# FFN unit order and product order, token-major attention values with late normalisation, and a held first merge matmul in the RWKV inverse

A Trainium2 kernel in Tile, reviewed for correctness before it was run.

## The reference

~~~python
import jax, jax.numpy as jnp
from jax import lax
import numpy as np
D_MODEL = 1024
BATCH = 1
SEQ = 512
DEPTH = 2
HEAD_DIM = 64
D_FF = 2816
D_PLE = 256
ATTN_Q_HEADS = 8
ATTN_KV_HEADS = 2
ATTN_GROUP = ATTN_Q_HEADS // ATTN_KV_HEADS
WINDOW = 128
ROPE_THETA = 500000.0
ROPE_DIM = HEAD_DIM // 4
MLSTM_HEADS = 4
MLSTM_CHUNK = 64
MLSTM_CONV = 4
GATE_CAP = 15.0
RWKV_HEADS = 4
RWKV_W_RANK = 64
RWKV_A_RANK = 64
RWKV_G_RANK = 128
RWKV_GN_EPS = 64e-5
NORM_EPS = 1e-6
NEG_INF = -1e30
ATTN_W = ATTN_Q_HEADS * HEAD_DIM
KV_W = ATTN_KV_HEADS * HEAD_DIM
MLSTM_W = MLSTM_HEADS * HEAD_DIM
RWKV_W = RWKV_HEADS * HEAD_DIM
D_MIX = ATTN_W + MLSTM_W + RWKV_W
ATTN_COLS = ATTN_W + 2 * KV_W
MLSTM_COLS = 4 * MLSTM_W + 2 * MLSTM_HEADS
RWKV_COLS = 3 * RWKV_W + RWKV_W_RANK + RWKV_A_RANK + RWKV_G_RANK
D_IN = ATTN_COLS + MLSTM_COLS + RWKV_COLS
kernel_name = "hybrid_mlstm_swa_rwkv7_block"
def rms_norm(x, gain):
    xf = x.astype(jnp.float32)
    y = xf * lax.rsqrt(jnp.mean(xf * xf, axis=-1, keepdims=True) + NORM_EPS)
    return (y * gain.astype(jnp.float32)).astype(x.dtype)
def swiglu(x, w_in, w_out):
    gate, up = jnp.split(x @ w_in, 2, axis=-1)
    return (jax.nn.silu(gate) * up) @ w_out
def rope_tables(positions):
    inv_freq = ROPE_THETA ** (-jnp.arange(0, ROPE_DIM, 2, dtype=jnp.float32) / ROPE_DIM)
    ang = positions.astype(jnp.float32)[..., None] * inv_freq
    return jnp.cos(ang)[:, :, None, :], jnp.sin(ang)[:, :, None, :]
def partial_rope(x, cos, sin):
    half = ROPE_DIM // 2
    x1 = x[..., :half].astype(jnp.float32)
    x2 = x[..., half:ROPE_DIM].astype(jnp.float32)
    rot = jnp.concatenate([x1 * cos - x2 * sin, x2 * cos + x1 * sin], axis=-1).astype(x.dtype)
    return jnp.concatenate([rot, x[..., ROPE_DIM:]], axis=-1)
def sliding_window_gqa(q, k, v, sinks):
    B, S = q.shape[:2]
    nb = S // WINDOW
    qb = q.reshape(B, nb, WINDOW, ATTN_KV_HEADS, ATTN_GROUP, HEAD_DIM)
    def band_keys(t):
        tb = t.reshape(B, nb, WINDOW, ATTN_KV_HEADS, HEAD_DIM)
        prev = jnp.pad(tb[:, :-1], ((0, 0), (1, 0), (0, 0), (0, 0), (0, 0)))
        return jnp.concatenate([prev, tb], axis=2)
    kb, vb = band_keys(k), band_keys(v)
    scores = jnp.einsum('bnqhgd,bnkhd->bnhgqk', qb, kb).astype(jnp.float32) * (HEAD_DIM ** -0.5)
    qi = jnp.arange(WINDOW)[:, None]
    kj = jnp.arange(2 * WINDOW)[None, :]
    lag = qi + WINDOW - kj
    in_band = (lag >= 0) & (lag < WINDOW)
    blk = jnp.arange(nb)[:, None, None]
    valid = in_band[None] & ((blk > 0) | (kj >= WINDOW)[None])
    scores = jnp.where(valid[None, :, None, None], scores, NEG_INF)
    sink = jnp.broadcast_to(
        sinks.astype(jnp.float32).reshape(1, 1, ATTN_KV_HEADS, ATTN_GROUP, 1, 1),
        scores.shape[:-1] + (1,))
    probs = jax.nn.softmax(jnp.concatenate([scores, sink], axis=-1), axis=-1)[..., :-1]
    out = jnp.einsum('bnhgqk,bnkhd->bnqhgd', probs.astype(v.dtype), vb)
    return out.reshape(B, S, ATTN_W)
def causal_depthwise_conv(x, w):
    return lax.conv_general_dilated(
        x, w[:, None, :].astype(x.dtype), window_strides=(1,),
        padding=((w.shape[0] - 1, 0),), dimension_numbers=('NWC', 'WIO', 'NWC'),
        feature_group_count=x.shape[-1])
def mlstm_chunkwise(q, k, v, i_pre, f_pre):
    B, S, H, D = q.shape
    L = MLSTM_CHUNK
    nc = S // L
    def chunks(t):
        return jnp.moveaxis(t.reshape((B, nc, L, H) + t.shape[3:]), 3, 1)
    q = chunks(q * (D ** -0.5))
    k = chunks(k)
    v = chunks(v)
    ig = chunks(i_pre)
    g = jnp.cumsum(chunks(jax.nn.log_sigmoid(f_pre)), axis=-1)
    g_tot = g[..., -1]
    a = g_tot[..., None] - g + ig
    m_loc = jnp.max(a, axis=-1)
    w_loc = jnp.exp(a - m_loc[..., None])
    c_loc = jnp.einsum('bhcl,bhclv,bhclk->bhcvk', w_loc, v, k)
    n_loc = jnp.einsum('bhcl,bhclk->bhck', w_loc, k)
    def carry_state(state, xs):
        c, n, m = state
        gt, ml, cl, nl = xs
        m_new = jnp.maximum(gt + m, ml)
        s_old = jnp.exp(gt + m - m_new)
        s_loc = jnp.exp(ml - m_new)
        c_new = s_old[..., None, None] * c + s_loc[..., None, None] * cl
        n_new = s_old[..., None] * n + s_loc[..., None] * nl
        return (c_new, n_new, m_new), (c, n, m)
    init = (jnp.zeros((B, H, D, D), jnp.float32), jnp.zeros((B, H, D), jnp.float32),
            jnp.full((B, H), NEG_INF, jnp.float32))
    xs = tuple(jnp.moveaxis(t, 2, 0) for t in (g_tot, m_loc, c_loc, n_loc))
    _, (c_prev, n_prev, m_prev) = lax.scan(carry_state, init, xs)
    c_prev = jnp.moveaxis(c_prev, 0, 2)
    n_prev = jnp.moveaxis(n_prev, 0, 2)
    m_prev = jnp.moveaxis(m_prev, 0, 2)
    causal = jnp.tril(jnp.ones((L, L), dtype=bool))
    d_intra = jnp.where(causal, g[..., :, None] - g[..., None, :] + ig[..., None, :], NEG_INF)
    inter = g + m_prev[..., None]
    m_row = jnp.maximum(inter, jnp.max(d_intra, axis=-1))
    w_intra = jnp.exp(d_intra - m_row[..., None])
    w_inter = jnp.exp(inter - m_row)
    s = jnp.einsum('bhcld,bhcsd->bhcls', q, k) * w_intra
    num = (jnp.einsum('bhcls,bhcsv->bhclv', s, v)
           + w_inter[..., None] * jnp.einsum('bhcvk,bhclk->bhclv', c_prev, q))
    den = jnp.sum(s, axis=-1) + w_inter * jnp.einsum('bhck,bhclk->bhcl', n_prev, q)
    h = num / jnp.maximum(jnp.abs(den), jnp.exp(-m_row))[..., None]
    return jnp.moveaxis(h, 1, 3).reshape(B, S, H, D)
def rwkv7_scan(r, decay, k, v, a_vec, b_vec):
    B, S, H, D = r.shape
    def step(state, xs):
        r_t, w_t, k_t, v_t, a_t, b_t = xs
        sa = jnp.einsum('bhvk,bhk->bhv', state, a_t)
        state = (state * w_t[:, :, None, :] + sa[..., None] * b_t[:, :, None, :]
                 + v_t[..., None] * k_t[:, :, None, :])
        return state, jnp.einsum('bhvk,bhk->bhv', state, r_t)
    xs = tuple(jnp.moveaxis(t, 1, 0) for t in (r, decay, k, v, a_vec, b_vec))
    _, y = lax.scan(step, jnp.zeros((B, H, D, D), jnp.float32), xs)
    return jnp.moveaxis(y, 0, 1)
def rwkv7_time_mix(u, mu, w0, w_up, a0, a_up, g_up, k_k, k_a, r_k, ln_w, ln_b):
    f32 = jnp.float32
    B, S, _ = u.shape
    u = u.astype(f32)
    prev = jnp.pad(u[:, :-1], ((0, 0), (1, 0), (0, 0)))
    u = u + (prev - u) * mu.astype(f32)
    r, k, v, xw, xa, xg = jnp.split(
        u, [RWKV_W, 2 * RWKV_W, 3 * RWKV_W, 3 * RWKV_W + RWKV_W_RANK,
            3 * RWKV_W + RWKV_W_RANK + RWKV_A_RANK], axis=-1)
    log_w = -jax.nn.softplus(-(w0.astype(f32) + jnp.tanh(xw) @ w_up.astype(f32))) - 0.5
    decay = jnp.exp(-jnp.exp(log_w))
    a = jax.nn.sigmoid(a0.astype(f32) + xa @ a_up.astype(f32))
    g = jax.nn.sigmoid(xg) @ g_up.astype(f32)
    def heads(t):
        return t.reshape(B, S, RWKV_HEADS, HEAD_DIM)
    kk = heads(k * k_k.astype(f32))
    kk = kk * lax.rsqrt(jnp.maximum(jnp.sum(kk * kk, axis=-1, keepdims=True), 1e-24))
    k = k * (1.0 + (a - 1.0) * k_a.astype(f32))
    r_h, k_h, v_h, a_h = heads(r), heads(k), heads(v), heads(a)
    y = rwkv7_scan(r_h, heads(decay), k_h, v_h, -kk, kk * a_h)
    mean = jnp.mean(y, axis=-1, keepdims=True)
    var = jnp.mean(jnp.square(y - mean), axis=-1, keepdims=True)
    y = ((y - mean) * lax.rsqrt(var + RWKV_GN_EPS) * ln_w.astype(f32).reshape(RWKV_HEADS, HEAD_DIM)
         + ln_b.astype(f32).reshape(RWKV_HEADS, HEAD_DIM))
    y = y + jnp.sum(r_h * k_h * r_k.astype(f32), axis=-1, keepdims=True) * v_h
    return y.reshape(B, S, RWKV_W) * g
def token_mixing(h, cos, sin, w_in, attn_sinks, mlstm_conv, mlstm_i_bias, mlstm_f_bias, mlstm_norm,
                 rwkv_mu, rwkv_w0, rwkv_w_up, rwkv_a0, rwkv_a_up, rwkv_g_up, rwkv_k_k, rwkv_k_a,
                 rwkv_r_k, rwkv_ln_w, rwkv_ln_b, w_out):
    f32 = jnp.float32
    B, S, _ = h.shape
    proj = h @ w_in
    attn_p, mlstm_p, rwkv_p = jnp.split(proj, [ATTN_COLS, ATTN_COLS + MLSTM_COLS], axis=-1)
    q_at, k_at, v_at = jnp.split(attn_p, [ATTN_W, ATTN_W + KV_W], axis=-1)
    q_at = partial_rope(q_at.reshape(B, S, ATTN_Q_HEADS, HEAD_DIM), cos, sin)
    k_at = partial_rope(k_at.reshape(B, S, ATTN_KV_HEADS, HEAD_DIM), cos, sin)
    v_at = v_at.reshape(B, S, ATTN_KV_HEADS, HEAD_DIM)
    y_attn = sliding_window_gqa(q_at, k_at, v_at, attn_sinks)
    qk_m, v_m, o_m, i_m, f_m = jnp.split(
        mlstm_p, [2 * MLSTM_W, 3 * MLSTM_W, 4 * MLSTM_W, 4 * MLSTM_W + MLSTM_HEADS], axis=-1)
    qk_m = jax.nn.silu(causal_depthwise_conv(qk_m, mlstm_conv))
    q_m, k_m = jnp.split(qk_m, 2, axis=-1)
    def m_heads(t):
        return t.astype(f32).reshape(B, S, MLSTM_HEADS, HEAD_DIM)
    i_pre = GATE_CAP * jnp.tanh((i_m.astype(f32) + mlstm_i_bias.astype(f32)) / GATE_CAP)
    f_pre = GATE_CAP * jnp.tanh((f_m.astype(f32) + mlstm_f_bias.astype(f32)) / GATE_CAP)
    h_m = mlstm_chunkwise(m_heads(q_m), m_heads(k_m), m_heads(v_m), i_pre, f_pre)
    h_m = (h_m * lax.rsqrt(jnp.mean(h_m * h_m, axis=-1, keepdims=True) + NORM_EPS)
           * mlstm_norm.astype(f32).reshape(MLSTM_HEADS, HEAD_DIM))
    y_mlstm = jax.nn.sigmoid(o_m.astype(f32)) * h_m.reshape(B, S, MLSTM_W)
    y_rwkv = rwkv7_time_mix(rwkv_p, rwkv_mu, rwkv_w0, rwkv_w_up, rwkv_a0, rwkv_a_up, rwkv_g_up,
                            rwkv_k_k, rwkv_k_a, rwkv_r_k, rwkv_ln_w, rwkv_ln_b)
    y = jnp.concatenate([y_attn, y_mlstm.astype(h.dtype), y_rwkv.astype(h.dtype)], axis=-1)
    return y @ w_out
def setup_inputs(seed: int = 0) -> dict:
    key = jax.random.key(seed)
    ks = iter(jax.random.split(key, 48))
    f32 = jnp.float32
    def normal(shape, scale):
        return scale * jax.random.normal(next(ks), shape, f32)
    def uniform(shape, lo, hi):
        return jax.random.uniform(next(ks), shape, f32, lo, hi)
    def gain(width):
        return 1.0 + normal((DEPTH, width), 0.05)
    x = normal((BATCH, SEQ, D_MODEL), 1.0)
    p = normal((DEPTH, BATCH, SEQ, D_PLE), 1.0)
    start = jax.random.randint(next(ks), (BATCH, 1), 0, 4096, jnp.int32)
    positions = start + jnp.arange(SEQ, dtype=jnp.int32)[None, :]
    return {
        'x': x,
        'p': p,
        'positions': positions,
        'ln_ffn1_pre': gain(D_MODEL),
        'ln_ffn1_post': gain(D_MODEL),
        'w_ffn1_in': normal((DEPTH, D_MODEL, 2 * D_FF), D_MODEL ** -0.5),
        'w_ffn1_out': normal((DEPTH, D_FF, D_MODEL), D_FF ** -0.5),
        'ln_mix_pre': gain(D_MODEL),
        'w_in': normal((DEPTH, D_MODEL, D_IN), D_MODEL ** -0.5),
        'attn_sinks': normal((DEPTH, ATTN_Q_HEADS), 0.5),
        'mlstm_conv': normal((DEPTH, MLSTM_CONV, 2 * MLSTM_W), MLSTM_CONV ** -0.5),
        'mlstm_i_bias': normal((DEPTH, MLSTM_HEADS), 0.1),
        'mlstm_f_bias': uniform((DEPTH, MLSTM_HEADS), 3.0, 6.0),
        'mlstm_norm': gain(MLSTM_W),
        'rwkv_mu': uniform((DEPTH, RWKV_COLS), 0.0, 1.0),
        'rwkv_w0': uniform((DEPTH, RWKV_W), -1.5, 0.5),
        'rwkv_w_up': normal((DEPTH, RWKV_W_RANK, RWKV_W), 0.1),
        'rwkv_a0': normal((DEPTH, RWKV_W), 0.1),
        'rwkv_a_up': normal((DEPTH, RWKV_A_RANK, RWKV_W), 0.5 * RWKV_A_RANK ** -0.5),
        'rwkv_g_up': normal((DEPTH, RWKV_G_RANK, RWKV_W), RWKV_G_RANK ** -0.5),
        'rwkv_k_k': 0.85 + normal((DEPTH, RWKV_W), 0.05),
        'rwkv_k_a': 1.0 + normal((DEPTH, RWKV_W), 0.05),
        'rwkv_r_k': normal((DEPTH, RWKV_HEADS, HEAD_DIM), 0.1),
        'rwkv_ln_w': gain(RWKV_W),
        'rwkv_ln_b': normal((DEPTH, RWKV_W), 0.01),
        'w_out': normal((DEPTH, D_MIX, D_MODEL), D_MIX ** -0.5),
        'ln_mix_post': gain(D_MODEL),
        'ln_ffn2_pre': gain(D_MODEL),
        'ln_ffn2_post': gain(D_MODEL),
        'w_ffn2_in': normal((DEPTH, D_MODEL, 2 * D_FF), D_MODEL ** -0.5),
        'w_ffn2_out': normal((DEPTH, D_FF, D_MODEL), D_FF ** -0.5),
        'ln_ple_pre': gain(D_MODEL),
        'w_ple_gate': normal((DEPTH, D_MODEL, D_MODEL), D_MODEL ** -0.5),
        'w_ple_proj': normal((DEPTH, D_PLE, D_MODEL), D_PLE ** -0.5),
        'ln_ple_post': gain(D_MODEL),
    }
def reference(x, p, positions, ln_ffn1_pre, ln_ffn1_post, w_ffn1_in, w_ffn1_out, ln_mix_pre, w_in,
              attn_sinks, mlstm_conv, mlstm_i_bias, mlstm_f_bias, mlstm_norm, rwkv_mu, rwkv_w0,
              rwkv_w_up, rwkv_a0, rwkv_a_up, rwkv_g_up, rwkv_k_k, rwkv_k_a, rwkv_r_k, rwkv_ln_w,
              rwkv_ln_b, w_out, ln_mix_post, ln_ffn2_pre, ln_ffn2_post, w_ffn2_in, w_ffn2_out,
              ln_ple_pre, w_ple_gate, w_ple_proj, ln_ple_post):
    cos, sin = rope_tables(positions)
    for l in range(DEPTH):
        x = x + 0.5 * rms_norm(swiglu(rms_norm(x, ln_ffn1_pre[l]), w_ffn1_in[l], w_ffn1_out[l]),
                               ln_ffn1_post[l])
        mix = token_mixing(rms_norm(x, ln_mix_pre[l]), cos, sin, w_in[l], attn_sinks[l],
                           mlstm_conv[l], mlstm_i_bias[l], mlstm_f_bias[l], mlstm_norm[l],
                           rwkv_mu[l], rwkv_w0[l], rwkv_w_up[l], rwkv_a0[l], rwkv_a_up[l],
                           rwkv_g_up[l], rwkv_k_k[l], rwkv_k_a[l], rwkv_r_k[l], rwkv_ln_w[l],
                           rwkv_ln_b[l], w_out[l])
        x = x + rms_norm(mix, ln_mix_post[l])
        x = x + 0.5 * rms_norm(swiglu(rms_norm(x, ln_ffn2_pre[l]), w_ffn2_in[l], w_ffn2_out[l]),
                               ln_ffn2_post[l])
        gate = jax.nn.sigmoid(rms_norm(x, ln_ple_pre[l]) @ w_ple_gate[l])
        x = x + rms_norm(gate * (p[l] @ w_ple_proj[l]), ln_ple_post[l])
    return x
_drawn_inputs = setup_inputs
def setup_inputs(seed=0):
    import zlib
    import numpy as np
    out = dict(_drawn_inputs(seed))
    spreads = {}
    factors = {'attn_sinks': 6.24,
     'mlstm_i_bias': 64.0,
     'rwkv_k_k': 46.236,
     'rwkv_ln_b': 7.908,
     'ln_ffn2_post': 2.904,
     'ln_ple_pre': 4.032}
    for name, (base, spread) in spreads.items():
        noise = np.random.default_rng([zlib.crc32(name.encode()), seed]).standard_normal(out[name].shape)
        drawn = base * np.exp(spread * noise) if base else spread * noise
        out[name] = __import__('jax').numpy.asarray(drawn.astype(out[name].dtype))
    for name, factor in factors.items():
        out[name] = (out[name] * factor).astype(out[name].dtype)
    return out
~~~

## The kernel before

This version passed the check below.

Parts that the change does not touch are left out, as marked.

~~~python
from contextlib import ExitStack
from itertools import cycle
import numpy as np
import concourse.bass as bass
import concourse.tile as tile
from concourse import mybir
from concourse.masks import make_identity
F32 = mybir.dt.float32
F32R = mybir.dt.float32r
I32 = mybir.dt.int32
AF = mybir.ActivationFunctionType
ALU = mybir.AluOpType
AX = mybir.AxisListType
D = 1024
S = 512
NT = 4
DFF = 2816
NM = DFF // 128
EPS = 1e-6
SLOT = 2048
NQ, NH, NW = 6, 6, 3
G, GF = 8, 3
BANKS = {"m": 2, "r": 3}
MAINL, AUXL = "mmoa", "brrr"
CONSTS, NCONST = {}, 0
MX = 1
OW = "0000"
PL = "000021"
TORD = (0, 2, 1, 3)
FSEQ = [[(q[0], int(q[1:])) for q in f.split()] for f in ("P0 S3 S4 P1 S5 S6 P2 S7 S8 S9", "S6 S7 S8 S9 S3 S4 S5")]
FTAIL = ((10,), (0, 1, 2, 10))
QL = "0100"
OE = "0000"
END = "XN"
NFL = {1: 1, 2: NT}
PLAN = ("AAAPAAAAAAAAAAAAAAPRARPARPAARRAPPAPA"
# ... lines 37 to 62 left out
class Trunk:
    def __init__(self, ctx, tc, ins, out, depth=2, phases="fmgp", dbg=False):
        self.dbg = dbg
        self.lanes()
# ... lines 67 to 72 left out
    def setup(self):
        ctx, tc, nc = self.ctx, self.tc, self.nc
        pool = lambda name, bufs=1, **k: ctx.enter_context(tc.tile_pool(name=name, bufs=bufs, **k))
# ... lines 76 to 83 left out
        self.ident = self.keep.tile([128, 128], F32, name="ident")
        make_identity(nc, self.ident)
        self.cen = self.keep.tile([128, 128], F32, name="cen")
        self.mhalf = self.keep.tile([128, 1], F32, name="mhalf")
        nc.gpsimd.memset(self.mhalf, -0.5)
        self.x = self.keep.tile([128, NT, D], F32, name="x")
        self.xh = self.keep.tile([128, 8, S], F32R, name="xh")
        self.xl = self.keep.tile([128, 8, S], F32R, name="xl")
    def open_slots(self):
        self.slots_pool = self.tc.tile_pool(name="slots", bufs=1)
# ... lines 94 to 96 left out
    def slot(self, tag, shape, name, dt=F32):
        assert np.prod(shape) <= SLOT
        return self.slots.tile([128] + list(shape), dt, tag=tag, name=name, bufs={"q": NQ, "h": NH}[tag])
    def pl_(self, i):
        return self.nc.gpsimd if PL[i] == "1" else self.nc.vector
    def gain(self, name, l):
        g = self.gains.tile([128, D], F32, tag="gain", name=name)
        q = self.nc.scalar if self.first else self.nc.sync
        for h in (slice(0, 512), slice(512, 1024)):
            q.dma_start(out=g[:, h], in_=self.ins[name][l:l + 1, h].to_broadcast([128, 512]))
        return g
    def lanes(self, main=MAINL, aux=AUXL, chain=""):
        self.main, self.aux = cycle(main), cycle(aux)
        self.chain = chain
    def bank(self, tag, name):
        return self.ps.tile([128, 512], F32, tag=tag, name=name, bufs=BANKS.get(tag, 1))
    def mm_tile(self, name):
        return self.bank(next(self.main), name)
    def aux_tile(self, name):
        return self.bank(next(self.aux), name)
    def split(self, hi, lo, src, eng=None):
        self.nc.scalar.activation(hi, src, AF.Copy)
        (eng or self.nc.vector).tensor_tensor(lo, src, hi.bitcast(F32), ALU.subtract)
    def wsplit(self, src, name, eng=None):
        w = self.wsp.tile([128, 2, src.shape[1]], F32R, tag="w", name=name)
        self.split(w[:, 0], w[:, 1], src, eng)
        return w[:, 0], w[:, 1]
    @staticmethod
    def cut(q, c):
        return [z[:, c] for z in q]
    def wblock(self, ap, name, slot=False, raw=None, eng=None):
        c = ap.shape[1]
        if raw is None:
            raw = self.wraw.tile([128, c], F32, tag="raw", name=name + "_r")
        self.nc.sync.dma_start(out=raw, in_=ap)
        if slot:
            w = self.slot("h", [2, c], name, F32R)
            self.split(w[:, 0], w[:, 1], raw, eng)
            w = w[:, 0], w[:, 1]
        else:
            w = self.wsplit(raw, name, eng)
        return [self.cut(w, slice(i * c // 2, (i + 1) * c // 2)) for i in range(2)]
    def mm3(self, out, a, b, first, last, shared=False):
        mm = self.nc.tensor.matmul
        mm(out, a[0], b[0], start=first, stop=False, skip_group_check=shared)
        mm(out, a[0], b[1], start=False, stop=False, skip_group_check=shared)
        mm(out, a[1], b[0], start=False, stop=last, skip_group_check=shared)
    def small(self, name, shape=(128, 1), dt=F32):
        n = int(np.prod(shape[1:]))
        return self.tmp.tile(list(shape), dt, tag=f"sm{self.chain}{n}", name=name, bufs=16 if n == 1 else 6)
    def rsqrt(self, v, shape):
        r = self.small("rs", shape)
        self.nc.gpsimd.tensor_tensor(r, v, self.mhalf.to_broadcast(list(shape)) if len(shape) == 2 else
                                     self.mhalf[:, :, None].to_broadcast(list(shape)), ALU.pow)
        return r
    def rms(self, ss, scale=1.0):
# ... lines 153 to 157 left out
    def ssq(self, src, name, scale=1.0, dve=False):
        junk = self.tmp.tile([128, 512], F32, tag="sg", name="junk")
# ... lines 160 to 165 left out
    def prenorm(self, t, gain, ffn=False):
        nc = self.nc
        v_, a_, g_ = nc.vector, nc.scalar, nc.gpsimd
        hs = [slice(0, 512), slice(512, 1024)]
        ss = [self.ssq(self.x[:, t, h], "ss_pre", dve=self.first and i == 1) for i, h in enumerate(hs)]
        r = self.rms(ss)
        xn = self.tmp.tile([128, D], F32, tag="xn", name="xn", bufs=1)
        for h in hs:
            v_.scalar_tensor_tensor(xn[:, h], self.x[:, t, h], r, gain[:, h], ALU.mult, ALU.mult)
        return lambda: self.turn(t, xn, ffn)
    def turn(self, t, xn, ffn):
# ... lines 177 to 199 left out
        t2, t3 = (self.tmp.tile([128, 4, 128], F32, tag="tb0", name="tx", bufs=4) for _ in range(2))
# ... lines 201 to 217 left out
    def out_evac(self, ps, gain, h, scale):
        tb = self.tmp.tile([128, 512], F32, tag=f"tb{h}", name="tb", bufs=4 - 2 * h)
        s = self.ssq(ps, f"ss_post{h}", scale)
        self.nc.vector.tensor_tensor(tb, ps, gain[:, h * 512:(h + 1) * 512], ALU.mult)
        return tb, s
    def out_proj(self, nb, part, blocks, gain, scale, after, tail):
        half0 = []
        for h in range(2):
# ... lines 226 to 256 left out
    def ending(self, h, finish):
        if h and END == "XN":
            self.flush(1)
        finish(NT - 1)
        if h and END == "NX":
            self.flush(1)
    def flush(self, n=NT):
# ... lines 264 to 267 left out
    def ffn_load(self, l, w, ms):
        rs = [self.slot("q", [2, 1024], "wr") for m in ms]
        for i in range(2):
            for m, r in zip(ms, rs):
                self.nc.sync.dma_start(out=r[:, i], in_=self.ins[f"w_ffn{w}_in"][l, m, i])
        return rs
    def ffn_early(self, l, w):
        self.xr = self.slot("h", [2, 8, 128], "xr")
        self.ffn_raw = self.ffn_load(l, w, range(GF))
        self.ffn_w1 = [self.wsplit(r[:, 0], "w1") for r in self.ffn_raw]
    def ffn_begin(self, l, w):
        for m in range(GF, G):
            r = self.wraw.tile([128, 1024], F32, tag="raw", name="w1_r")
            self.nc.sync.dma_start(out=r, in_=self.ins[f"w_ffn{w}_in"][l, m, 0])
            self.ffn_w1.append(self.wsplit(r, "w1"))
    def ffn(self, l, w, after):
        nc, tc = self.nc, self.tc
        v_, a_, g_ = nc.vector, nc.scalar, nc.gpsimd
        post = self.gain(f"ln_ffn{w}_post", l)
        xs = (self.xh, self.xl)
        L, H = slice(0, 256), slice(256, 512)
        plain = lambda ks, ts: [q[:, ks, ts] for q in xs]
        tx = [[q[:, 0], q[:, 1]] for q in self.tx]
        k1, k2 = slice(0, 4), slice(4, 8)
        right = {1: plain(k1, L), 2: plain(k2, L), 3: plain(k2, H), 4: tx[2], 5: plain(k1, H), 6: tx[0], 7: tx[1]}
        hs = []
        lo, hi = slice(0, 512), slice(512, 1024)
        def product(n, q, out, first=True, last=True):
            for k in range(4):
                self.mm3(out, [a[:, k * 128:(k + 1) * 128] for a in q], [b[:, k] for b in right[n]],
                         first and k == 0, last and k == 3, not (first and last))
        places = lambda m: (L, H) if m % 2 else (H, L)
        early = {}
        def one(m):
            pa = self.mm_tile("p12")
            if m % 4 == 0:
                self.ffn_a = self.slot("h", [4, 512], "gates")
            early[m] = pa, self.ffn_a[:, m % 4]
            product(1, self.cut(self.ffn_w1[m], lo), pa[:, L], True, False)
            a_.activation(self.ffn_a[:, m % 4, places(m)[1]], pa[:, L], AF.Copy)
        def two(m):
            pa, a = early[m]
            product(2, self.cut(self.ffn_w1[m], hi), pa[:, L], False, True)
            a_.activation(a[:, places(m)[0]], pa[:, L], AF.Copy)
        def left(m):
            r = self.ffn_raw[m] if m < GF else self.ffn_load(l, w, [m])[0]
            if m < G:
                return r, *early[m]
            return r, self.mm_tile("p12"), self.tmp.tile([128, S], F32, tag="tb0", name="gate", bufs=4)
        def gate(m, pa, a, q):
            product(1, self.cut(q, lo), pa[:, L])
            product(2, self.cut(q, hi), pa[:, H])
            a_.activation(a[:, (H, L)[m % 2]], pa[:, L], AF.Copy)
        def unit(m, r, pa, a):
            sx, sy = (self.wraw.tile([128, 1024], F32, tag="raw", name="ws") for _ in range(2))
            v_.tensor_tensor(sx.rearrange("p (i c) -> p i c", i=2), r[:, :, lo],
                             r[:, 1].rearrange("p (i c) -> p i c", i=2), ALU.add)
            v_.tensor_tensor(sy[:, lo], sx[:, hi], r[:, 0, lo], ALU.add)
            v_.tensor_tensor(sy[:, hi], sy[:, lo], r[:, 0, hi], ALU.add)
            sx, sy = self.wsplit(sx, "w75"), self.wsplit(sy, "w63")
            u2 = [self.tmp.tile([128, 512], F32R, tag="sg", name="w4") for _ in range(2)]
            self.split(u2[0], u2[1], r[:, 1, hi])
            pc, pb, pd = self.aux_tile("p63"), self.aux_tile("p75"), self.mm_tile("p4")
            b = self.tmp.tile([128, S], F32, tag="tb1", name="up", bufs=2)
            P, Q = places(m)
            product(6, self.cut(sy, lo), pc[:, L])
            v_.tensor_tensor(a[:, Q], pc[:, L], a[:, Q if m < G else P], ALU.add)
            product(7, self.cut(sx, lo), pb[:, P])
            product(5, self.cut(sx, hi), pb[:, Q])
            v_.tensor_tensor(b.rearrange("p (i t) -> p i t", i=2), pb.rearrange("p (i t) -> p i t", i=2),
                             a[:, None, Q].to_broadcast([128, 2, 256]), ALU.add)
            if m >= G:
                v_.tensor_tensor(a[:, P], pa[:, H], a[:, P], ALU.add)
            product(3, self.cut(sy, hi), pc[:, H])
            v_.tensor_tensor(a[:, Q], pc[:, H], b[:, Q], ALU.add)
            v_.tensor_tensor(b[:, Q], pb[:, Q], b[:, P], ALU.add)
            a_.activation(a, a, AF.Silu)
            product(4, u2, pd[:, L])
            v_.tensor_tensor(b[:, P], b[:, P], pd[:, L], ALU.subtract)
            if m % 4 == 0:
                hs.append(self.slot("h", [8, 256], "h"))
            v_.scalar_tensor_tensor(hs[m // 4][:, m % 4 * 2:m % 4 * 2 + 2], b.rearrange("p (i t) -> p i t", i=2), -1.0,
                                    a.rearrange("p (i t) -> p i t", i=2), ALU.mult, ALU.mult)
        for m in range(G + 1):
            if m in NFL:
                self.flush(NFL[m])
            if m < G:
                one(m)
            if m:
                two(m - 1)
        self.flush()
        for m in range(NM):
            r, pa, a = left(m)
            if m >= G:
                gate(m, pa, a, self.wsplit(r[:, 0], "w12"))
            unit(m, r, pa, a)
        wo = self.ins[f"w_ffn{w}_out"]
        self.ffn_out(hs, lambda h, b: wo[l, h, b], post, 0.5, after)
    def ffn_out(self, hs, blocks, gain, scale, after):
        nc = self.nc
        v_, a_, g_ = nc.vector, nc.scalar, nc.gpsimd
        L, H = slice(0, 256), slice(256, 512)
        cut = self.cut
        raw = lambda b: hs[b // 2][:, 4 * (b % 2):4 * (b % 2) + 4]
        kept, half0 = {}, []
        order = ((1, 0), (2, 3))
        def plain(h, b, slot=False):
            w = self.wblock(blocks(h, b), "wo", slot)
            if b not in kept:
                q = self.slot("q", [2, 4, 256], "hq", F32R)
                self.split(q[:, 0], q[:, 1], raw(b))
                kept[b] = q
            return w, kept[b]
        def left(b, r, h):
            i = FIRSTS.index(b) % 4
            x = (self.xh, self.xl)[i // 2].rearrange("p a b -> p (a b)")[:, i % 2 * 2048:i % 2 * 2048 + 2048]
            x = x.rearrange("p (e i t) -> p e i t", e=2, i=4)
            q = {n: x[:, :, i] for i, n in enumerate((5, 7, 6, 3))}
            q.update({n: r[:, i] for n, i in ((1, 1), (2, 2), (4, 3))})
            if h and FIRSTS.index(b) >= len(FIRSTS) - 4:
                return q
            z = self.wraw.tile([128, 1024], F32, tag="raw", name="hs")
# ... lines 390 to 392 left out
            v_.tensor_tensor(z[:, 3], z[:, 2], r[:, 2], ALU.add)
            self.split(x[:, 0], x[:, 1], z)
            return q
        def right(ap):
# ... lines 397 to 405 left out
        for h in range(2):
            banks = {n: self.bank(t, f"y{h}_{n}").rearrange("p (u d) -> p u d", u=2)
                     for n, t in ((1, "b"), (6, "r"), (7, "r"), (5, "r"), (2, "m"), (3, "m"), (4, "o"), (8, "a"))}
            seen = set()
            def add(n, u, a, b, last):
                us = slice(u * 128, u * 128 + 128)
                if type(b) is list:
# ... lines 413 to 415 left out
                for i, (x, y) in enumerate(todo):
                    nc.tensor.matmul(banks[n][:, u], x, y, start=n not in seen, stop=last and i == len(todo) - 1,
                                     skip_group_check=True)
                    seen.add(n)
            def one(w, q, t, last):
                for j in range(2):
                    for n, c in zip(((2, 3), (4, 8))[t // 2], ((H, L), (L, H))[j]):
# ... lines 423 to 425 left out
            FIRSTS = [b for k, b in FSEQ[0] if k == "S"]
            for k, b in body:
# ... lines 428 to 431 left out
                else:
                    A, B = left(b, raw(b), h), right(blocks(h, b))
# ... lines 434 to 444 left out
            def finish(t):
                tb = self.tmp.tile([128, 512], F32, tag=f"tb{h}", name="tb", bufs=4 - 2 * h)
# ... lines 447 to 465 left out
    def ple(self, l, after):
# ... lines 467 to 470 left out
        for h in range(2):
# ... lines 472 to 478 left out
            def finish(t):
                tb = self.tmp.tile([128, 512], F32, tag=f"tb{h}", name="tb", bufs=4 - 2 * h)
                nc.scalar.activation(tb, pg[t], AF.Sigmoid)
                nc.vector.tensor_tensor(tb, tb, pj[t], ALU.mult)
                s = self.ssq(tb, f"ss_ple{h}")
                hs = slice(h * 512, (h + 1) * 512)
                nc.vector.tensor_tensor(tb, tb, post[:, hs], ALU.mult)
                if h == 0:
                    half0.append((tb, s))
                else:
                    self.postnorm(t, half0[t], (tb, s), 1.0)
                    self.late.append(after(t))
            if h and hasattr(after, "early"):
                after.early()
            for t in range(NT):
                for k in range(8):
                    self.mm3(pg[t], [q[:, k, t * 128:(t + 1) * 128] for q in (self.xh, self.xl)], ws[k // 2][k % 2],
                             k == 0, k == 7)
                if t:
                    finish(t - 1)
                if h and t > 1:
                    self.flush(1)
            self.ending(h, finish)
    def fm_proj(self, ap, name, halves=False):
        w = self.wblock(ap, name)
        ps = self.mm_tile(name)
        for sl in ((slice(0, 256), slice(256, 512)) if halves else (slice(0, 512),)):
            for k in range(8):
                self.mm3(ps[:, sl], [q[:, k % 4 * 128:k % 4 * 128 + 128] for q in w[k // 4]],
                         [q[:, k, sl] for q in (self.xh, self.xl)], k == 0, k == 7)
        return ps
    def tm_proj(self, aps, cols, name, eng=None):
        ws = [w for ap in aps for w in self.wblock(ap, name, eng=eng)]
        two = 512 // cols
        for t in range(NT):
            if t % two == 0:
                ps = self.mm_tile(name)[:, 0:two * cols].rearrange("p (a c) -> p a c", a=two)
            k = 0
            for w in ws:
                for i in range(w[0].shape[1] // cols):
                    self.mm3(ps[:, t % two], [q[:, k, t * 128:(t + 1) * 128] for q in (self.xh, self.xl)],
                             [q[:, i * cols:(i + 1) * cols] for q in w], k == 0, k == 7)
                    k += 1
            if t % two == two - 1:
                yield from [(t - two + 1 + i, ps[:, i]) for i in range(two)]
    def region(self, off, shape, arena=None):
        t = (arena or self.arena)[:, off:off + int(np.prod(shape))]
        if len(shape) == 1:
            return t
        names = "abcd"[:len(shape)]
        return t.rearrange(f"p ({' '.join(names)}) -> p {' '.join(names)}", **dict(zip(names, shape)))
    def mix(self, l, after):
        nc, tc = self.nc, self.tc
        self.yh, self.yl = self.xh, self.xl
        self.close_slots()
        xd = self.dram.tile([NT, 128, D], F32, tag="xd", name="xd")
# ... lines 535 to 537 left out
        with tc.tile_pool(name="arena", bufs=1) as pa:
            self.arena = pa.tile([128, 16384], F32, name="arena")
            cs = self.region(0, [SLOT])
            o = 0
            def load(n, ap):
# ... lines 543 to 546 left out
                return t
            self.pf = pf = load(38, self.ins["mix_cols"][l])
            self.consts = load(NCONST, self.ins["consts"])
            self.rows = load(272, self.ins["mix_rows"][l:l + 1].to_broadcast([128, 272]))
            self.gup = load(256, self.ins["rwkv_g_up"][l])
            self.om = om = cs[:, o:o + 10]
            assert o + 10 <= SLOT
            nc.vector.scalar_tensor_tensor(self.cen, self.const("bones"), -1.0 / 64, self.ident, ALU.mult, ALU.add)
            nc.vector.tensor_scalar(om[:, 0:8], pf[:, 0:8], -1.0, 1.0, op0=ALU.mult, op1=ALU.add)
            nc.vector.tensor_scalar(om[:, 8:10], pf[:, 14:16], -1.0, 1.0, op0=ALU.mult, op1=ALU.add)
            with tc.tile_pool(name="arena2", bufs=1) as pb:
                self.arena2 = pb.tile([128, 6144], F32, name="arena2")
# ... lines 559 to 562 left out
                with tc.tile_pool(name="keys", bufs=1) as pk:
                    self.bkt = pk.tile([128, 2048], F32, name="bk")
# ... lines 565 to 569 left out
                    self.mg = self.gains.tile([128, D], F32, tag="gain", name="mg")
                    self.rwkv_scores()
                with tc.tile_pool(name="parts", bufs=1) as pk:
                    self.parts = pk.tile([128, 2048], F32R, name="parts")
# ... lines 574 to 581 left out
        if not self.dbg:
            orders = ((2, 0, 1, 3), (3, 2, 0, 1))
            self.out_proj(4, lambda h, i: [[q[:, 2 * orders[h][i] + j] for q in (self.yh, self.yl)] for j in range(2)],
                          lambda h, i: wo[l, h, orders[h][i]], post, 1.0, after, 4)
        else:
            for t in range(8):
                o = self.ytile()
                nc.vector.tensor_tensor(o, self.yh[:, t].bitcast(F32), self.yl[:, t].bitcast(F32), ALU.add)
                nc.sync.dma_start(out=self.out[:, t], in_=o)
    def weave(self, l):
        lanes = {"A": ("o", "ab", "T"), "R": ("m", "r", "R"), "M": ("m", "r", "M"), "P": ("oab", "b", "")}
        chains = {"A": self.attention(l), "R": self.rwkv_scan(), "M": self.mlstm(l), "P": self.mlstm_gate(l)}
        cycles = {}
        held = {}
        done = set()
        count = dict.fromkeys(chains, 0)
        def run(c):
            if c in done:
                return
            if c in "RM" and held.pop(c, None) and "P" not in done:
                while "P" not in done:
                    run("P")
            while c == "M" and c not in cycles and "A" not in done and count["A"] < 7:
                run("A")
            count[c] += 1
            if c not in cycles:
                self.lanes(*lanes[c])
            else:
                self.main, self.aux, self.chain = cycles[c]
            r = next(chains[c], "end")
            cycles[c] = self.main, self.aux, self.chain
            if r == "back":
                held[c] = True
            if r == "end":
                done.add(c)
            if c in "AP" and "A" in done and "P" in done:
                for t, y in enumerate(self.ys):
                    ts = slice(t * 128, (t + 1) * 128)
                    self.split(self.yh[:, 0:4, ts], self.yl[:, 0:4, ts], y.rearrange("p (a i) -> p a i", a=4),
                               self.pl_(1))
                done.add("Y")
        for c in PLAN:
            run(c)
        for c in "APRM":
            while c not in done:
                run(c)
    def ytile(self):
        return self.tmp.tile([128, 512], F32, tag="tb0", name="yt", bufs=4)
    def shift_mix(self, ps, c, out):
        nc = self.nc
        nc.scalar.activation(out, ps, AF.Copy, scale=self.om[:, c:c + 1])
        nc.vector.scalar_tensor_tensor(out[:, 1:], ps[:, :S - 1], self.pf[:, c:c + 1], out[:, 1:], ALU.mult, ALU.add)
    def rwkv_prep(self, l):
        nc = self.nc
        pf, om = self.pf, self.om
        v_, a_, g_, mm, tr = nc.vector, nc.scalar, nc.gpsimd, nc.tensor.matmul, nc.tensor.transpose
        K = float(np.exp(np.float32(-0.5)))
        w = self.ins["w_rw"]
        hr = [slice(0, 64), slice(64, 128)]
        lw = self.gains.tile([128, 512], F32, tag="gain", name="lw")
        nc.sync.dma_start(out=lw, in_=self.ins["lw"][l])
        rst = self.region(16128, [256]).bitcast(mybir.dt.bfloat16)
        g_.memset(rst, 1.0)
        g_.memset(rst[:, 0:S:64], 0.0)
        t1 = lambda name: self.tmp.tile([128, S], F32, tag="tb1", name=name, bufs=2)
# ... lines 647 to 649 left out
        self.bvs = bvs = self.tmp.tile([128, 2, S], F32, tag="xn", name="bvs", bufs=1)
        vs = []
        self.pl = pl = self.tmp.tile([128, 8, 2], F32, tag="pl", name="pl", bufs=1)
        self.shift_mix(self.fm_proj(w[l, 0], "pkrv", True), 0, wa)
        a_.activation(wa[0:64], wa[0:64], AF.Tanh)
        R = lambda q: q.rearrange("p (c t) -> p c t", c=8)
        Q = lambda q: q.rearrange("p (j e t) -> p j e t", j=4, e=2)
        for p in range(2):
# ... lines 658 to 661 left out
            v = self.tmp.tile([128, S], F32, tag="sg", name="v")
# ... lines 663 to 706 left out
    def rwkv_scores(self):
# ... lines 708 to 710 left out
        R = lambda q: q.rearrange("p (c t) -> p c t", c=8)
# ... lines 712 to 761 left out
        self.ats = [self.tmp.tile([128, 4, 128], F32, tag="sg", name="at") for _ in range(2)]
# ... lines 763 to 794 left out
    def rwkv_scan(self):
# ... lines 796 to 800 left out
        st2 = self.tmp.tile([128, S], F32, tag="tb1", name="st", bufs=2)
# ... lines 802 to 858 left out
    def rwkv_norm(self, yt, eng):
# ... lines 860 to 864 left out
        sq = self.tmp.tile([128, 8, 64], F32, tag="sg", name="ysq")
# ... lines 866 to 871 left out
    def rwkv_back(self, yt, j):
# ... lines 873 to 880 left out
        R = lambda q: q.rearrange("p (c t) -> p c t", c=4)
        for p in range(2):
            yn = self.yn[p][:, ts]
            v_.scalar_tensor_tensor(R(yn), pt[:, :, p], pf[:, 18 + p:19 + p], R(self.bvs[:, p, ts]), ALU.mult, ALU.add)
            v_.tensor_tensor(yn, yn, pg[:, p], ALU.mult)
            self.split(self.yh[:, 6 + p, ts], self.yl[:, 6 + p, ts], yn)
    def invert_blocks(self, sm, z, w):
        nc = self.nc
        v_, mm = nc.vector, nc.tensor.matmul
        sd, zd, tt = (w[:, 256 * i:256 * i + 256].rearrange("q (a b) -> q a b", a=16) for i in range(3))
        ds = [self.dram.tile([8, 16, 16, 16], F32, tag=f"d{i}", name=f"d{i}") for i in range(2)]
        blk = [slice(16 * b, 16 * b + 16) for b in range(8)]
        for b in range(8):
            nc.sync.dma_start(out=ds[0][b].rearrange("u p t -> p u t"), in_=sm[blk[b], :, blk[b % 4]])
        nc.sync.dma_start(out=sd, in_=ds[0].rearrange("b u p t -> (b u) p t"))
        g_ = nc.gpsimd
        g_.memset(zd, 0.0)
        g_.memset(zd.rearrange("q a b -> q (a b)")[:, 0:256:17], 1.0)
        for j in range(15):
            n, m = j + 1, 15 - j
            tmp = tt[:, :n, :m]
            g_.tensor_tensor(tmp, zd[:, :n, j:j + 1].to_broadcast([128, n, m]),
                             sd[:, j:j + 1, j + 1:].to_broadcast([128, n, m]), ALU.mult)
            g_.tensor_tensor(zd[:, :n, j + 1:], zd[:, :n, j + 1:], tmp, ALU.add)
        nc.sync.dma_start(out=ds[1].rearrange("b u p t -> (b u) p t"), in_=zd)
# ... lines 906 to 908 left out
    def invert_merge(self, q, sm, z, w):
        nc = self.nc
        v_, mm = nc.vector, nc.tensor.matmul
        f4 = lambda q: q.rearrange("p (c t) -> p c t", c=4)
        hr = [slice(0, 64), slice(64, 128)]
        t0s, gms = ([f4(w[:, o + 256 * i:o + 256 * i + 256]) for i in range(2)] for o in (0, 512))
        mask = [self.const(m)[:, None, :].to_broadcast([128, 4, 64]) for m in ("m1", "m2")]
        def prod(lhs, rhs, name):
            pt = f4(self.aux_tile(name)[:, 0:256])
            for c in range(4):
                for h in hr:
                    mm(pt[h, c], lhs[h, c], rhs[h, c] if rhs is not None else self.ident[h, h], start=True, stop=True)
            return pt
        grp = [(z[:, 8 * q + 4 * i:8 * q + 4 * i + 4], sm[:, 8 * q + 4 * i:8 * q + 4 * i + 4], t0s[i], gms[i])
               for i in range(2)]
        for zq, sq, t0, gm in grp:
            nc.scalar.activation(t0, prod(zq, None, "pt0"), AF.Copy)
            yield
        for lev in range(2):
            for zq, sq, t0, gm in grp:
                v_.tensor_tensor(gm, prod(sq, t0, "pgi"), mask[lev], ALU.mult)
                yield
            if lev == 0:
                for zq, sq, t0, gm in grp:
                    v_.tensor_tensor(t0, t0, prod(zq, gm, "pt1"), ALU.add)
                    yield
            for zq, sq, t0, gm in grp:
                v_.tensor_tensor(zq, zq, prod(gm, zq, "pz"), ALU.add)
                yield
    def mlstm_proj(self, l):
        nc = self.nc
        pf, rows = self.pf, self.rows
        v_, a_, g_, mm, tr = nc.vector, nc.scalar, nc.gpsimd, nc.tensor.matmul, nc.tensor.transpose
        hr = [slice(0, 64), slice(64, 128)]
        self.qm = qm = self.region(6144, [2, S])
        self.kT = kT = self.region(8192, [2, S])
        self.ng = ng = self.gains.tile([128, D], F32, tag="gain", name="ng").rearrange("p (t c) -> p t c", t=NT)
        vg = self.wsp.tile([128, 2112], F32, tag="w", name="vg")
        off = 0
        def T(name, shape, **k):
            nonlocal off
            n = int(np.prod(shape[1:]))
            t = vg[:, off:off + n]
            off += n
# ... lines 953 to 956 left out
        for i in range(4):
            ps = self.fm_proj(self.ins["w_qk"][l, i], "pqk")
            acc = self.mg[:, 0:512]
            tap = lambda j: pf[:, 22 + 4 * i + j:23 + 4 * i + j]
            a_.activation(acc, ps, AF.Copy, scale=tap(3))
            for j in range(1, 4):
                v_.scalar_tensor_tensor(acc[:, j:], ps[:, :S - j], tap(3 - j), acc[:, j:], ALU.mult, ALU.add)
# ... lines 964 to 1019 left out
    def mlstm(self, l):
# ... lines 1021 to 1034 left out
        H = lambda o: self.mg[:, o:o + 256].rearrange("p (h d) -> p h d", h=4)
# ... lines 1036 to 1120 left out
    def rope_tables(self):
        nc = self.nc
        v_ = nc.vector
        K = self.keep
        sh = [128, NT, 8]
        tt = self.tmp.tile([128, S], F32, tag="tb1", name="rope", bufs=2)
# ... lines 1127 to 1133 left out
        BIG = 12582912.0
# ... lines 1135 to 1152 left out
        cc = K.tile([128, NT, 16], F32, name="cc")
        ss = K.tile([128, NT, 16], F32, name="ss")
# ... lines 1155 to 1173 left out
    def attention(self, l):
# ... lines 1175 to 1186 left out
        def prepare(t):
# ... lines 1188 to 1196 left out
            for j in range(4):
                tr(pq[:, j], qq[:, t, 2 * j:2 * j + 2].rearrange("p h d -> p (h d)"), self.ident)
            for g, h in enumerate(hr):
                a_.activation(qs[h, g], pq[h], AF.Copy)
                v_.tensor_tensor(qs[hr[1 - g], g], pq[h], qs[h, g].bitcast(F32), ALU.subtract)
            pk = self.aux_tile("pkt")[:, 0:256].rearrange("p (g i) -> p g i", g=2)
            kd = self.region(15616 + 256 * (t % 2), [2, 2, 64])
            g_.tensor_copy(kd, kv[:, t, 0:2, None].to_broadcast([128, 2, 2, 64]))
            for g in range(2):
                tr(pk[:, g], kd[:, g].rearrange("p a d -> p (a d)"), self.ident)
            ts = slice(t % 2 * 128, t % 2 * 128 + 128)
            self.split(kh[:, :, ts], kl[:, :, ts], pk)
        def softmax(t, g):
            k0 = 128 if t % 2 == 0 else 0
            nk = 256 if t else 128
            ks = slice(0, nk)
            pr = pp[:, g]
            mx = self.small("mx", (128, 4))
            for j in range(2):
                pS = self.aux_tile("pS").rearrange("p (a k) -> p a k", a=2)
                for h in range(2):
                    mm(pS[:, h, :nk], qs[:, g, 2 * j + h], kh[:, g, ks], start=True, stop=False)
                    mm(pS[:, h, :nk], qs[:, g, 2 * j + h], kl[:, g, ks], start=False, stop=True)
                for h in range(2):
                    i = 2 * j + h
                    v_.tensor_tensor_reduce(pr[:, i, :nk], pS[:, h, :nk], self.const("amask")[:, k0:k0 + nk],
                                            1.0, 0.0, ALU.add, ALU.max, mx[:, i:i + 1])
            v_.scalar_tensor_tensor(mx, mx, -1.0, ns[:, 4 * g:4 * g + 4], ALU.mult, ALU.min)
            es = self.small("es", (128, 4))
            v_.tensor_tensor(es, sinks[:, 4 * g:4 * g + 4], mx, ALU.add)
            a_.activation(es, es, AF.Exp)
            sm = self.small("sm", (128, 4))
            for i in range(4):
                a_.activation(pr[:, i, :nk], pr[:, i, :nk], AF.Exp, bias=mx[:, i:i + 1], accum_out=sm[:, i:i + 1])
            v_.tensor_tensor(sm, sm, es, ALU.add)
            v_.reciprocal(sm, sm)
            n = 4 - int(PL[4])
            for i in range(n):
                v_.tensor_scalar_mul(pr[:, i, :nk], pr[:, i, :nk], sm[:, i:i + 1])
            if n < 4:
                g_.tensor_tensor(pr[:, n:, :nk], pr[:, n:, :nk], sm[:, n:, None].to_broadcast([128, 4 - n, nk]), ALU.mult)
        def values(t, g):
            nb = 2 if t else 1
            pr = pp[:, g]
            if g == 0:
                po[0] = self.mm_tile("po")
            for b in range(nb):
                pT = self.aux_tile("pT").rearrange("p (a i) -> p a i", a=4)
                for i in range(4):
                    tr(pT[:, i], pr[:, i, b * 128:(b + 1) * 128], self.ident)
                sb = sbs[:, b]
                if b:
                    v_.tensor_copy(sb, pT.rearrange("p a i -> p (a i)"))
                else:
                    a_.activation(sb, pT.rearrange("p a i -> p (a i)"), AF.Copy)
                mm(po[0][hr[g]], kv[:, t - (t + b) % 2, 2 + g], sb, start=b == 0, stop=b == nb - 1)
            if g:
                y = self.ytile()
                a_.activation(y, po[0], AF.Copy)
                ys.append(y)
        po = [None]
        self.ys = ys = []
        for u in range(2 * NT):
            if u % 2 == 0:
                prepare(u // 2)
            softmax(u // 2, u % 2)
            if u:
                values((u - 1) // 2, (u - 1) % 2)
            yield
        values(NT - 1, 1)
    def run(self):
        self.setup()
        seq = []
        for l in range(self.depth):
            for ph in self.phases:
                seq.append((ph, l))
        pre_name = {"f": "ln_ffn1_pre", "m": "ln_mix_pre", "g": "ln_ffn2_pre", "p": "ln_ple_pre"}
        def enter(ph, l):
            box = {}
            def after(t):
                if not box:
                    box["g"] = self.gain(pre_name[ph], l)
                    if self.first:
                        load_first()
                if t == 1 and ph in "fg":
                    self.ffn_begin(l, 1 if ph == "f" else 2)
                return self.prenorm(t, box["g"], ph in "fg")
# ... lines 1284 to 1287 left out
        self.late = []
        self.first = True
        def load(t, n):
            for h in range(0, D, D // n):
                hs = slice(h, h + D // n)
                self.nc.sync.dma_start(out=self.x[:, t, hs], in_=self.ins["x"][t * 128:(t + 1) * 128, hs])
        def load_first():
            load(0, 2)
# ... lines 1296 to 1321 left out
def pack(inputs):
# ... lines 1323 to 1346 left out
    o["w_qk"] = kn(ml[:, :, :512], 4)
    def tm(v, nb):
        c = v.shape[-1]
        return np.ascontiguousarray(v.reshape(2, nb, 8 // nb, 128, c).transpose(0, 1, 3, 2, 4)).reshape(2, nb, 128, -1)
# ... lines 1351 to 1373 left out
def kernel(**inputs):
# ... lines 1375 to 1378 left out
    for name, a in pack(inputs).items():
        a = np.ascontiguousarray(a)
        arrays[f"in_{name}"] = a
        aps[name] = nc.dram_tensor(f"in_{name}", a.shape, mybir.dt.from_np(a.dtype), kind="ExternalInput").ap()
    out = nc.dram_tensor("out_0", (S, D), F32, kind="ExternalOutput").ap()
# ... lines 1384 to 1389 left out
~~~

## The change

The FFN units run in the order `UNITS`, so the first eight units, whose gate products are already made, alternate with units that still need them, and the products of a unit start from the split that is ready first. Attention multiplies unnormalised probabilities by V with queries on partitions. It applies the reciprocal row sum while evacuating PSUM, and transposes the result back to feature-major once the projections have finished reading `xh`/`xl`. The first merge matmuls of the triangular inverse are queued behind the first `pvif` projection group, so that TensorE does not stall on them.

~~~diff
--- before.py
+++ after.py
@@ -19,8 +19,9 @@
 EPS = 1e-6
 SLOT = 2048
 NQ, NH, NW = 6, 6, 3
 G, GF = 8, 3
+UNITS = (0, 1, 2, 8, 9, 3, 10, 4, 11, 12, 5, 13, 6, 14, 15, 7, 16, 17, 18, 19, 20, 21)
 BANKS = {"m": 2, "r": 3}
 MAINL, AUXL = "mmoa", "brrr"
 CONSTS, NCONST = {}, 0
 MX = 1
@@ -139,9 +140,9 @@
     def mm3(self, out, a, b, first, last, shared=False):
         mm = self.nc.tensor.matmul
         mm(out, a[0], b[0], start=first, stop=False, skip_group_check=shared)
         mm(out, a[0], b[1], start=False, stop=False, skip_group_check=shared)
-        mm(out, a[1], b[0], start=False, stop=last, skip_group_check=shared)
+        return mm(out, a[1], b[0], start=False, stop=last, skip_group_check=shared)
     def small(self, name, shape=(128, 1), dt=F32):
         n = int(np.prod(shape[1:]))
         return self.tmp.tile(list(shape), dt, tag=f"sm{self.chain}{n}", name=name, bufs=16 if n == 1 else 6)
     def rsqrt(self, v, shape):
@@ -289,9 +290,9 @@
         plain = lambda ks, ts: [q[:, ks, ts] for q in xs]
         tx = [[q[:, 0], q[:, 1]] for q in self.tx]
         k1, k2 = slice(0, 4), slice(4, 8)
         right = {1: plain(k1, L), 2: plain(k2, L), 3: plain(k2, H), 4: tx[2], 5: plain(k1, H), 6: tx[0], 7: tx[1]}
-        hs = []
+        hs = {}
         lo, hi = slice(0, 512), slice(512, 1024)
         def product(n, q, out, first=True, last=True):
             for k in range(4):
                 self.mm3(out, [a[:, k * 128:(k + 1) * 128] for a in q], [b[:, k] for b in right[n]],
@@ -321,32 +322,33 @@
         def unit(m, r, pa, a):
             sx, sy = (self.wraw.tile([128, 1024], F32, tag="raw", name="ws") for _ in range(2))
             v_.tensor_tensor(sx.rearrange("p (i c) -> p i c", i=2), r[:, :, lo],
                              r[:, 1].rearrange("p (i c) -> p i c", i=2), ALU.add)
+            w75 = self.wsplit(sx, "w75")
             v_.tensor_tensor(sy[:, lo], sx[:, hi], r[:, 0, lo], ALU.add)
             v_.tensor_tensor(sy[:, hi], sy[:, lo], r[:, 0, hi], ALU.add)
-            sx, sy = self.wsplit(sx, "w75"), self.wsplit(sy, "w63")
+            w63 = self.wsplit(sy, "w63")
             u2 = [self.tmp.tile([128, 512], F32R, tag="sg", name="w4") for _ in range(2)]
             self.split(u2[0], u2[1], r[:, 1, hi])
             pc, pb, pd = self.aux_tile("p63"), self.aux_tile("p75"), self.mm_tile("p4")
             b = self.tmp.tile([128, S], F32, tag="tb1", name="up", bufs=2)
             P, Q = places(m)
-            product(6, self.cut(sy, lo), pc[:, L])
+            product(7, self.cut(w75, lo), pb[:, P])
+            product(5, self.cut(w75, hi), pb[:, Q])
+            product(6, self.cut(w63, lo), pc[:, L])
             v_.tensor_tensor(a[:, Q], pc[:, L], a[:, Q if m < G else P], ALU.add)
-            product(7, self.cut(sx, lo), pb[:, P])
-            product(5, self.cut(sx, hi), pb[:, Q])
             v_.tensor_tensor(b.rearrange("p (i t) -> p i t", i=2), pb.rearrange("p (i t) -> p i t", i=2),
                              a[:, None, Q].to_broadcast([128, 2, 256]), ALU.add)
             if m >= G:
                 v_.tensor_tensor(a[:, P], pa[:, H], a[:, P], ALU.add)
-            product(3, self.cut(sy, hi), pc[:, H])
+            product(3, self.cut(w63, hi), pc[:, H])
             v_.tensor_tensor(a[:, Q], pc[:, H], b[:, Q], ALU.add)
             v_.tensor_tensor(b[:, Q], pb[:, Q], b[:, P], ALU.add)
             a_.activation(a, a, AF.Silu)
             product(4, u2, pd[:, L])
             v_.tensor_tensor(b[:, P], b[:, P], pd[:, L], ALU.subtract)
-            if m % 4 == 0:
-                hs.append(self.slot("h", [8, 256], "h"))
+            if m // 4 not in hs:
+                hs[m // 4] = self.slot("h", [8, 256], "h")
             v_.scalar_tensor_tensor(hs[m // 4][:, m % 4 * 2:m % 4 * 2 + 2], b.rearrange("p (i t) -> p i t", i=2), -1.0,
                                     a.rearrange("p (i t) -> p i t", i=2), ALU.mult, ALU.mult)
         for m in range(G + 1):
             if m in NFL:
@@ -355,9 +357,9 @@
                 one(m)
             if m:
                 two(m - 1)
         self.flush()
-        for m in range(NM):
+        for m in UNITS:
             r, pa, a = left(m)
             if m >= G:
                 gate(m, pa, a, self.wsplit(r[:, 0], "w12"))
             unit(m, r, pa, a)
@@ -515,11 +517,13 @@
                 ps = self.mm_tile(name)[:, 0:two * cols].rearrange("p (a c) -> p a c", a=two)
             k = 0
             for w in ws:
                 for i in range(w[0].shape[1] // cols):
-                    self.mm3(ps[:, t % two], [q[:, k, t * 128:(t + 1) * 128] for q in (self.xh, self.xl)],
+                    end = self.mm3(ps[:, t % two], [q[:, k, t * 128:(t + 1) * 128] for q in (self.xh, self.xl)],
                              [q[:, i * cols:(i + 1) * cols] for q in w], k == 0, k == 7)
                     k += 1
+            if name == "pvif" and t == 0:
+                self.held = end.ins
             if t % two == two - 1:
                 yield from [(t - two + 1 + i, ps[:, i]) for i in range(two)]
     def region(self, off, shape, arena=None):
         t = (arena or self.arena)[:, off:off + int(np.prod(shape))]
@@ -616,10 +620,13 @@
                 done.add(c)
             if c in "AP" and "A" in done and "P" in done:
                 for t, y in enumerate(self.ys):
                     ts = slice(t * 128, (t + 1) * 128)
-                    self.split(self.yh[:, 0:4, ts], self.yl[:, 0:4, ts], y.rearrange("p (a i) -> p a i", a=4),
-                               self.pl_(1))
+                    self.main, self.aux, self.chain = cycles["A"]
+                    pt = self.aux_tile("pat").rearrange("p (a i) -> p a i", a=4)
+                    for j in range(4):
+                        self.nc.tensor.transpose(pt[:, j], y[:, j * 128:(j + 1) * 128], self.ident)
+                    self.split(self.yh[:, 0:4, ts], self.yl[:, 0:4, ts], pt)
                 done.add("Y")
         for c in PLAN:
             run(c)
         for c in "APRM":
@@ -918,12 +925,17 @@
             for c in range(4):
                 for h in hr:
                     mm(pt[h, c], lhs[h, c], rhs[h, c] if rhs is not None else self.ident[h, h], start=True, stop=True)
             return pt
+        def first(zq):
+            if q:
+                return prod(zq, None, "pt0")
+            with self.tc.issue_after(self.held):
+                return prod(zq, None, "pt0")
         grp = [(z[:, 8 * q + 4 * i:8 * q + 4 * i + 4], sm[:, 8 * q + 4 * i:8 * q + 4 * i + 4], t0s[i], gms[i])
                for i in range(2)]
         for zq, sq, t0, gm in grp:
-            nc.scalar.activation(t0, prod(zq, None, "pt0"), AF.Copy)
+            nc.scalar.activation(t0, first(zq), AF.Copy)
             yield
         for lev in range(2):
             for zq, sq, t0, gm in grp:
                 v_.tensor_tensor(gm, prod(sq, t0, "pgi"), mask[lev], ALU.mult)
@@ -1229,33 +1241,31 @@
             for i in range(4):
                 a_.activation(pr[:, i, :nk], pr[:, i, :nk], AF.Exp, bias=mx[:, i:i + 1], accum_out=sm[:, i:i + 1])
             v_.tensor_tensor(sm, sm, es, ALU.add)
             v_.reciprocal(sm, sm)
-            n = 4 - int(PL[4])
-            for i in range(n):
-                v_.tensor_scalar_mul(pr[:, i, :nk], pr[:, i, :nk], sm[:, i:i + 1])
-            if n < 4:
-                g_.tensor_tensor(pr[:, n:, :nk], pr[:, n:, :nk], sm[:, n:, None].to_broadcast([128, 4 - n, nk]), ALU.mult)
+            rc[g] = sm
         def values(t, g):
             nb = 2 if t else 1
             pr = pp[:, g]
             if g == 0:
-                po[0] = self.mm_tile("po")
+                po[0] = self.mm_tile("po").rearrange("p (a g d) -> p a g d", a=4, g=2)
+                ys.append(self.ytile())
             for b in range(nb):
                 pT = self.aux_tile("pT").rearrange("p (a i) -> p a i", a=4)
                 for i in range(4):
                     tr(pT[:, i], pr[:, i, b * 128:(b + 1) * 128], self.ident)
-                sb = sbs[:, b]
                 if b:
-                    v_.tensor_copy(sb, pT.rearrange("p a i -> p (a i)"))
+                    v_.tensor_copy(sbs[:, b], pT.rearrange("p a i -> p (a i)"))
                 else:
-                    a_.activation(sb, pT.rearrange("p a i -> p (a i)"), AF.Copy)
-                mm(po[0][hr[g]], kv[:, t - (t + b) % 2, 2 + g], sb, start=b == 0, stop=b == nb - 1)
-            if g:
-                y = self.ytile()
-                a_.activation(y, po[0], AF.Copy)
-                ys.append(y)
+                    a_.activation(sbs[:, b], pT.rearrange("p a i -> p (a i)"), AF.Copy)
+            for i in range(4):
+                for b in range(nb):
+                    mm(po[0][:, i, g], sbs[:, b, i * 128:(i + 1) * 128], kv[:, t - (t + b) % 2, 2 + g],
+                       start=b == 0, stop=b == nb - 1)
+            v_.tensor_tensor(ys[t].rearrange("p (a g d) -> p a g d", a=4, g=2)[:, :, g], po[0][:, :, g],
+                             rc[g][:, :, None].to_broadcast([128, 4, 64]), ALU.mult)
         po = [None]
+        rc = {}
         self.ys = ys = []
         for u in range(2 * NT):
             if u % 2 == 0:
                 prepare(u // 2)
~~~

## The check

The check is the build for the chip, then a run in the instruction-level simulator with its race detector on. The run must end, and the outputs must be finite and agree with the reference within bounds. The ways it can end:

A. it passes
B. a data race: two accesses to the same memory (SBUF, PSUM or DRAM) that nothing orders, a PSUM bank conflict among them
C. a semaphore race: a wait that different increments can meet, or an increment or clear that is not ordered with a wait and can change what the wait sees
D. deadlock or hang: instructions wait on each other for ever, whether the build finds the cycle, the simulator stops, or the run times out
E. NaN or inf turns up in an output or on the way
F. wrong values: finite, but they differ from the reference by more than the check allows
G. a read of memory that was never written or still holds another tile's data, or an access out of bounds
H. the build refuses the kernel: no space, an operand or instruction that the hardware rules do not allow, or a check of the builder such as low-precision accumulation
I. the chip stops the program with an error

## The review, before the run

**FFN order.** `UNITS` names each of 0..21 exactly once. Units 0–2 come first and use `ffn_raw`; every other unit loads its own `q` slot. For m < G, `left` returns the early gate, and `pa` is only read under `if m >= G`.

**Slots of tag "h" (six).** First writes are now xr, gates0, gates1, hs0, hs2, hs1, hs3, hs4, hs5.
- gates0 is last read in unit 3 (position 5), and gates1 in unit 7 (position 15).
- When hs3 opens at position 9, the live tiles are gates1, hs0, hs2, hs1 and hs3, five in all.
- hs4 and hs5 open at positions 16 and 20, after gates1 is free, for a peak of six. Strict rotation also works: hs3, hs4 and hs5 land on xr, gates0 and gates1, all dead by then.
- `hs` is now a dict keyed by `m // 4`, and `hs[b // 2]` reads the same blocks.

**Unit body.** `sx` is not overwritten, so splitting it into `w75` before `sy` is built is safe. `w` tiles still come as w12, w75, w63. The bank `pb` is now first written before `pc`, but the aux cycle `brrr` never needs more than the three `r` banks. Products 7 and 5 each close their group before the next opens, as before.

**Attention algebra.** `lhsT = sbs[:, b, i*128:(i+1)*128]` is [keys, queries] and `kv[...]` is [keys, 64], so the output is [queries, 64] at `po[:, i, g]`. `y` is laid out (a g d). Transposing column block j gives partitions (g d) for a = j, which is the old `yh[:, a, ts]` layout. Normalising after the product is exact algebra, because the factor is constant over the keys of a row, and the row sum already includes the sink. Exponents are at most zero, so nothing overflows.

**PSUM groups in `po`.** Eight groups per query tile share one bank. The Trainium skill's page "PSUM — Partial Sum Buffer" says that a start clears the written-bits of the whole bank but not the data. With i outer and b inner, group i ends before group i+1 starts. One danger is that `i=1, b=0` needs only `sbs[:, 0]` and could overtake `i=0, b=1`. Tile orders same-bank accesses within a tensor, so it cannot. Reading finished columns after a later start is already done with `pb`. The g = 0 evacuation reads only `[:, :, g]`, which has been written.

**Reciprocals.** `rc[g] = sm` lives one step longer. Softmax u+1 adds mx, es and sm, so four tiles are live against `bufs=6` of tag `smT4`. `values(u-1)` uses the opposite g from the softmax just run, so `rc[g]` is the right tile.

**Final transposes.** They run once, after A and P are both done. They use A's lanes a/b, which R and M do not touch. `split` defaults to VectorE, as `pl_(1)` did, with one PSUM input. All writes to `yh` still follow the reads of `xh` by the projections.

**Held matmul.** `issue_after` covers only the TensorE instructions of `prod`; the ScalarE copy is traced outside it. `self.held` must be set earlier in program order, so the added edge points backward. The `pvif` caller is not shown. A call of `invert_merge(0)` ahead of it would fail at build.

**Least trusted place.** `ys` tiles now take their `tb0` slot at g = 0, one A step earlier, and all four stay live until the final transposes. `tb0` has four buffers. If P needed a `tb0` tile between the last two A steps, the transposes would wait for P and P for a slot. No visible line of P or R takes one there, but parts of those chains are left out.

Chances: A 76%, B 2%, C 1%, D 8%, E 1%, F 5%, G 2%, H 4%, I 1%.

Forecast: A

## The result

The version passed the check. It also gave the right result on a Trainium2 chip.

## Which parts matter

Each of these was run through the same check:

- the change without its part at lines 1233 to 1258 (from `n = 4 - int(PL[4])`) of the kernel before: gave wrong values ("output 0 (1, 512, 1024): relative error 4.386e-01 (under 2e-2 is asked for); farthest at (0, 1, 428): -3.9277660846710205 for 5.869449138641357")

## Why

**The two halves of the attention change agree on layout.** In `values`, `mm(po[0][:, i, g], sbs[:, b, i * 128:(i + 1) * 128], kv[:, t - (t + b) % 2, 2 + g], ...)` puts queries on partitions and (head block i, g, d) along the row. `yh` must have features on partitions, and `self.nc.tensor.transpose(pt[:, j], y[:, j * 128:(j + 1) * 128], self.ident)` restores that block by block. The run that leaves out the part at lines 1233 to 1258 keeps these transposes but feeds them the old feature-major `y`. Each block is 128 by 128, so the build accepted it, and the output was finite with relative error 4.386e-01. That run shows the pair must change together.

**One PSUM bank carries eight accumulation groups.** With `for i in range(4):` outside `for b in range(nb):`, each group ends (`stop=b == nb - 1`) before the next `start=b == 0`. The Trainium skill's page "PSUM — Partial Sum Buffer" says that a start clears the written-bits of the whole bank on the written quadrants and leaves the data, so finished columns keep their sums. With the loops exchanged, four groups would be open together. On a chip, by that page, the later starts would clear the first group's bits, and its `b = 1` product would overwrite its `b = 0` product wherever `nb` is 2 (not run).

**Normalisation reads the right reciprocals.** At u the code runs softmax for u and then `values` for u - 1. One shared reciprocal would already be replaced; `rc[g]` is not, because consecutive u differ in g. Tag `smT4` has six buffers and three are drawn per softmax; if nothing else draws from it (no printed line does), a rotating reuse would reach the `sm` of u - 1 only in softmax u + 1, after `values` for u - 1 has been issued. The factor is constant over the keys of a row, so scaling after the product is the same algebra.

**`yh` aliases `xh`.** The writes of the attention columns keep the old guard: they are traced once, when both A and P are in `done`. The bank tags come from `cycles["A"]`, that is a and b.

**The FFN order.** `UNITS` is a permutation of 0 to 21. Under it unit 8 opens its `hs` block before unit 4. The old `hs.append` would then have put that block at index 1, and `hs[m // 4]` would have asked for index 2 of a two-element list, a Python error at build (not run). `if m // 4 not in hs:` removes that.

For tag "h", the ninth first write is `hs[5]`, and xr, gates0 and gates1 are finished by then, which leaves six live tiles in six slots. In a unit from G up, p12 and p4 are consecutive draws from the `mmoa` cycle, which has two `m` banks, so p4 need not wait for p12's bank; a unit below G draws only p4. Running products 7 and 5 first starts the unit on `w75`, the split that is written first; `w75` had its last reader before `w63` in the old order too.

**The held matmuls.** `issue_after(self.held)` covers only the TensorE work of `prod` for q = 0. It adds ordering and changes no operand.

**Not settled.** The FFN reorder and the hold were not left out separately, so no run shows what either does alone. The place where `pvif` is projected is not printed; the passing build shows that `held` existed when first used. No timing is shown.

## On a chip

A simulator pass alone does not show that the physical written-bits and bank access times behave as modelled, but this version also gave the right result on a Trainium2 chip, as the result states. Every group in `po` opens with `start=b == 0`, so by the PSUM page it does not depend on bits left by an earlier kernel; how the result varies over repeated chip runs is not shown.

## The review in hindsight

The forecast was right. The steps that decided it were the layout argument ("Transposing column block j gives partitions (g d) for a = j") and the group order in `po` ("With i outer and b inner, group i ends before group i+1 starts"). The run with the attention part left out confirms that the first was a place where values could go wrong.

One small gap remains. For the FFN the review traced the aux cycle but not the main cycle `mmoa`. Units below G now draw one bank and the others two, in mixed order; the check comes out safe, since a unit holds at most two consecutive draws.

The sentence that a call of `invert_merge(0)` ahead of the projection "would fail at build" holds if that order occurs in the first layer, where `self.held` would not yet exist. If it occurred in the second layer alone, `self.held` would still name the first layer's matmul, and the hold would do nothing.

The place named as least trusted, the earlier `tb0` draw of `ys`, did not fail.

## What to carry to other kernels

When a change flips the layout of an intermediate, check its producer and its consumer together. A square 128 by 128 transpose builds either way, and the run with only one half gave finite wrong values. When several accumulation groups share a PSUM bank, check that each ends before the next start: on trn2 a start clears the written-bits of the whole bank on the quadrants it writes.
